# A change to a kernel

A Trainium2 kernel in Tile. Each change is traced through the code before it is run; then its result is given, and at the end why.

## The inputs

From the reference program:

~~~python
D_MODEL = 2048
BATCH = 1
SEQ = 256
DEPTH = 1
GRID_W = 64
CTX_LEN = 256
N_MOD = 9
D_FF = 5504
A_HEADS = 8
A_HEAD_DIM = 128
A_DIM = A_HEADS * A_HEAD_DIM
A_CHUNK = 128
ROWS_PER_CHUNK = A_CHUNK // GRID_W
SSD_HEADS = 16
SSD_HEAD_DIM = 64
SSD_DIM = SSD_HEADS * SSD_HEAD_DIM
SSD_GROUPS = 2
SSD_HPG = SSD_HEADS // SSD_GROUPS
SSD_STATE = 128
SSD_CHUNK = 128
CONV_W = 5
XBC_DIM = SSD_DIM + 2 * SSD_GROUPS * SSD_STATE
MIX_DIM = A_DIM + SSD_DIM
IN_COLS = 2 * A_DIM + SSD_DIM + XBC_DIM + 2 * SSD_HEADS
EPS = 1e-6
kernel_name = 'hybrid_gmlp_ssd_macaron_prefix_block'
_first_inputs = setup_inputs
_narrow_inputs = setup_inputs
~~~

The reference program's inputs, by name, type and shape:

~~~text
x: float32 [1, 256, 2048]
c: float32 [1, 2048]
ctx: float32 [1, 256, 2048]
c_ctx: float32 [2048]
w_mod: float32 [1, 2048, 18432]
b_mod: float32 [1, 18432]
norm_ffn1: float32 [1, 2048]
ffn1_w_gate: float32 [1, 2048, 5504]
ffn1_w_up: float32 [1, 2048, 5504]
ffn1_w_down: float32 [1, 5504, 2048]
norm_mix: float32 [1, 2048]
w_in: float32 [1, 2048, 4640]
conv_w: float32 [1, 5, 1536]
conv_b: float32 [1, 1536]
dt_bias: float32 [1, 2, 16]
a_log: float32 [1, 2, 16]
d_skip: float32 [1, 16]
ssd_norm_g: float32 [1, 1024]
gmlp_norm_g: float32 [1, 1024]
gmlp_norm_b: float32 [1, 1024]
gmlp_w_s: float32 [1, 8, 128, 128]
gmlp_b_s: float32 [1, 8, 128]
w_out: float32 [1, 2048, 2048]
norm_ffn2: float32 [1, 2048]
ffn2_w_gate: float32 [1, 2048, 5504]
ffn2_w_up: float32 [1, 2048, 5504]
ffn2_w_down: float32 [1, 5504, 2048]
norm_final: float32 [2048]
~~~

## The kernel

This version passes the check below. Parts that the changes do not touch are left out, as marked.

~~~python
from collections import deque
from contextlib import ExitStack
import concourse.bass as bass
import concourse.tile as tile
from concourse import mybir
from concourse.masks import make_identity
from concourse._compat import with_exitstack
F32 = mybir.dt.float32
F32R = mybir.dt.float32r
AF = mybir.ActivationFunctionType
ALU = mybir.AluOpType
PSUM = bass.MemoryType.PSUM
P = 128
D = 2048
KT = D // P
KP = KT // 2
DFF = 5504
FT = DFF // P
TX = 256
T = 512
A_DIM = 1024
SSD = 1024
NH = 16
EPS = 1e-6
O1 = 2048
O2 = 3072
O3 = 4608
NSLOT = 70
EARLY = 10
@with_exitstack
def tile_block(ctx: ExitStack, tc: tile.TileContext, a, out: bass.AP):
    nc = tc.nc
    cp = ctx.enter_context(tc.tile_pool(name="cp", bufs=1))
    sp = ctx.enter_context(tc.tile_pool(name="sp", bufs=NSLOT))
    rp = ctx.enter_context(tc.tile_pool(name="rp", bufs=7))
    wp = ctx.enter_context(tc.tile_pool(name="wp", bufs=3))
    gp = ctx.enter_context(tc.tile_pool(name="gp", bufs=4, space=PSUM))
    dp = ctx.enter_context(tc.tile_pool(name="dp", bufs=2, space=PSUM))
    mp = ctx.enter_context(tc.tile_pool(name="mp", bufs=2, space=PSUM))
    count = [0]
    def uid(s):
        count[0] += 1
        return f"{s}_{count[0]}"
    def slot(shape, dt=F32, n="s"):
        return sp.tile(shape, dt, tag="slot", name=uid(n))
    def const(shape, n, dt=F32):
        return cp.tile(shape, dt, tag=n, name=n)
    def small(t, src):
        nc.gpsimd.dma_start(t, src)
    def raw(shape, src):
        t = rp.tile(shape, F32, tag="raw", name=uid("raw"))
        nc.sync.dma_start(t, src)
        return t
    def split(src, shape):
        hi = wp.tile(shape, F32R, tag="hi", name=uid("hi"))
        lo = wp.tile(shape, F32R, tag="lo", name=uid("lo"))
        a = nc.scalar.copy(hi, src)
        b = nc.vector.tensor_tensor(lo, src, hi.bitcast(F32), op=ALU.subtract)
        if pinned[0]:
            pinned[0] -= 1
            tc.keep_in_program_order(a)
            tc.keep_in_program_order(b)
        return hi, lo
    pinned = [0]
    def loaded(shape, src):
        return lambda: split(raw(shape, src), shape)
    def loaded1(w, k0, nk, c0, n):
        def f():
            return parts_of(raw([P, nk, n], krows(w, k0, nk, c0, n)), nk, n)
        return f
    def parts_of(wr, nk, n):
        res = []
        for i in range(nk):
            h, l = slot([P, n], F32R, n="wh"), slot([P, n], F32R, n="wl")
            nc.scalar.copy(h, wr[:, i, :])
            nc.vector.tensor_tensor(l, wr[:, i, :], h.bitcast(F32), op=ALU.subtract)
            res.append((h, l))
        return res
    def bank():
        return gp.tile([P, 512], F32, tag="gu", name=uid("gu"))
    def dbank():
        return dp.tile([P, 512], F32, tag="dn", name=uid("dn"))
    def mbank():
        return mp.tile([P, 512], F32, tag="mi", name=uid("mi"))
    def mm3(ps, w, x, first, last):
        wh, wl = w
        xh, xl = x
        nc.tensor.matmul(ps, lhsT=wh, rhs=xh, start=first, stop=False)
        nc.tensor.matmul(ps, lhsT=wh, rhs=xl, start=False, stop=False)
        nc.tensor.matmul(ps, lhsT=wl, rhs=xh, start=False, stop=last)
    def krows(w, k0, nk, c0, n):
        return w[k0 * P:(k0 + nk) * P, c0:c0 + n].rearrange("(k p) n -> p k n", p=P)
    tt = nc.vector.tensor_tensor
    stt = nc.vector.scalar_tensor_tensor
    ts = nc.vector.tensor_scalar
    act = nc.scalar.activation
    ptt = nc.gpsimd.tensor_tensor
    bias_bc = const([P, 32], "bias_bc")
    small(bias_bc, a["dt_bias"].rearrange("o d h -> o (d h)").partition_broadcast(P))
    alog_bc = const([P, 32], "alog_bc")
    small(alog_bc, a["a_log"].rearrange("o d h -> o (d h)").partition_broadcast(P))
    dsk = const([P, NH], "dsk")
    small(dsk, a["d_skip"].partition_broadcast(P))
    cv = const([P, 2, KT], "cv")
    nc.sync.dma_start(cv[:, 0, :], a["c"].rearrange("b (p j) -> (b p) j", j=KT))
    nc.sync.dma_start(cv[:, 1, :], a["c_ctx"].rearrange("(p j) -> p j", j=KT))
    v1 = slot([P, P], n="v1")
    v2 = slot([P, P], n="v2")
    v3 = slot([P, P], n="v3")
    off = {}
    n1 = 0
    vectors = []
    for n, k in (("norm_ffn1", 16), ("norm_mix", 16), ("norm_ffn2", 16), ("conv_b", 12)):
        vectors.append((v1[n1:n1 + k, :], a[n].rearrange("o (r q) -> (o r) q", q=P)))
        off[n] = n1
        n1 += k
    vectors.append((v1[n1:n1 + 8, :], a["gmlp_b_s"].rearrange("o h q -> (o h) q")))
    off["gmlp_b_s"] = n1
    n1 += 8
    vectors.append((v2[0:60, :], a["conv_w"].rearrange("o w (r q) -> (o w r) q", q=P)))
    bm = a["b_mod"].rearrange("o (r q) -> (o r) q", q=P)
    vectors.append((v2[60:76, :], bm[128:144, :]))
    vectors.append((v3, bm[0:128, :]))
    xin = {}
    for q in range(4):
        for i in range(4):
            t = slot([P, 512], n="xin")
            src = (a["x"] if i < 2 else a["ctx"])[0]
            nc.sync.dma_start(t, src[(i % 2) * P:(i % 2 + 1) * P, q * 512:(q + 1) * 512])
            xin[i, q] = t
            if q and vectors and i % 2:
                nc.sync.dma_start(*vectors.pop(0))
    for dst, src in vectors:
        nc.sync.dma_start(dst, src)
    ident = const([P, P], "ident")
    make_identity(nc, ident)
    ones = const([P, P], "ones")
    nc.gpsimd.memset(ones, 1.0)
    sc = const([P, KT, 32], "sc")
    nc.gpsimd.memset(sc, 0.0)
    act(sc[:, :, 0:2].rearrange("p j v -> p v j"), cv, AF.Silu)
    def mask(n, step, mult, op):
        m = const([P, P], n)
        nc.gpsimd.affine_select(
            out=m, in_=ones, compare_op=op, fill=0.0, base=0,
            pattern=[[step, P]], channel_multiplier=mult,
        )
        return m
    LE = mask("LE", 1, -1, ALU.is_ge)
    LT = mask("LT", 1, -1, ALU.is_gt)
    GE = mask("GE", -1, 1, ALU.is_ge)
    GT = mask("GT", -1, 1, ALU.is_gt)
    tasks = []
    side = deque()
    credit = [0.0]
    def add(load, mm, steps=0, budget=0.0):
        tasks.append([load, mm, [], steps, budget])
    def then(f):
        tasks[-1][2].append(f)
    def work(budget):
        credit[0] = min(credit[0], 3.0) + budget
        while side and credit[0] > 0:
            cost, f = side.popleft()
            credit[0] -= cost
            f()
    def staged(items, lag=1):
        for t in range(len(items) + lag * (max(len(i) for i in items) - 1)):
            for j in range(len(items)):
                if j <= t and (t - j) % lag == 0 and (t - j) // lag < len(items[j]):
                    side.append(items[j][(t - j) // lag])
    def run():
        ready = deque()
        n = 0
        for t in range(len(tasks)):
            while n < len(tasks) and n <= t + 2:
                ready.append(tasks[n][0] and tasks[n][0]())
                n += 1
            load, mm, after, steps, budget = tasks[t]
            mm(ready.popleft())
            for f in after:
                f()
            step(steps)
            work(budget)
    XT = [slot([P, 2, TX], n="xt") for _ in range(KP)]
    XC = [slot([P, 2, TX], n="xc") for _ in range(KP)]
    def xpair(kp, v):
        return (XT if v == 0 else XC)[kp]
    def xcol(k, v):
        return xpair(k // 2, v)[:, k % 2, :]
    def rstd(r, src, n):
        ts(r, src, 1.0 / n, EPS, op0=ALU.mult, op1=ALU.add)
        act(r, r, AF.Sqrt)
        nc.vector.reciprocal(r, r)
    root_of_one = const([P, 1], "root_of_one")
    def root_table():
        tc.keep_in_program_order(act(root_of_one, ones[:, 0:1], AF.Sqrt))
    def rstd_rows(sums, nt):
        st = {}
        def total():
            ps = mbank()
            for j, pieces in enumerate(sums()):
                for i, x in enumerate(pieces):
                    nc.tensor.matmul(ps[:, j:j + 1], lhsT=x, rhs=ones[:, 0:1], start=(i == 0), stop=(i == len(pieces) - 1))
            st["ps"] = ps
        def root():
            r = slot([P, nt], n="r")
            rstd(r, st["ps"][:, 0:nt], D)
            dg = st["dg"] = slot([P, nt, P], n="dg")
            tt(dg, ident.unsqueeze(1).broadcast_to([P, nt, P]), r.unsqueeze(2).broadcast_to([P, nt, P]), op=ALU.mult)
        def spread():
            ps = mbank()
            nc.tensor.matmul(ps[:, 0:nt * P], lhsT=ones, rhs=st["dg"], start=True, stop=True)
            R = st["R"] = slot([P, nt * P], n="R")
            nc.scalar.copy(R, ps[:, 0:nt * P])
        return st, [(0.0, total), (1.0, root), (0.0, spread)]
    acc = []
    for kp in range(KP):
        for v in range(2):
            ps = bank()
            for k in range(2):
                for i in range(2):
                    kx = 2 * kp + k
                    nc.tensor.transpose(ps[:, k * TX + i * P:k * TX + (i + 1) * P],
                                        xin[2 * v + i, kx // 4][:, (kx % 4) * P:(kx % 4 + 1) * P], ident)
            x = xpair(kp, v)
            (nc.vector.tensor_copy if kp % 2 == 0 or v == 0 else nc.scalar.copy)(x, ps.rearrange("p (k t) -> p k t", k=2))
            sq = slot([P, 2, TX], n="sq")
            act(sq, x, AF.Square)
            if kp == 0:
                acc.append(sq)
            else:
                (ptt if v else tt)(acc[v], acc[v], sq, op=ALU.add)
    hh, hl = [], []
    def h_new():
        hh.clear()
        hl.clear()
        for _ in range(KT):
            hh.append(slot([P, T], F32R, n="hh"))
            hl.append(slot([P, T], F32R, n="hl"))
    def modulated(kp, vs, R, G, S, mul):
        st = {}
        a0, a1 = vs[0] * TX, (vs[-1] + 1) * TX
        def scale():
            for v in vs:
                st[v] = slot([P, 2, TX], n="xr")
                mul(st[v], xpair(kp, v), R(v).unsqueeze(1).broadcast_to([P, 2, TX]), op=ALU.mult)
        def affine():
            for i in range(2):
                k = 2 * kp + i
                t = st["t", i] = slot([P, a1 - a0], n="t")
                for v in vs:
                    act(t[:, v * TX - a0:(v + 1) * TX - a0], st[v][:, i, :], AF.Identity, scale=G(k, v), bias=S(k, v))
        def parts():
            for i in range(2):
                k = 2 * kp + i
                t, h = st["t", i], hh[k][:, a0:a1]
                nc.vector.tensor_copy(h, t)
                tt(hl[k][:, a0:a1], t, h.bitcast(F32), op=ALU.subtract)
        return [(0.0, scale), (0.1, affine), (1.06 * len(vs), parts)]
    vt = const([P, 272], "vt")
    def small_turn():
        vps = mbank()
        nc.tensor.transpose(vps[:, 0:n1], v1[0:n1, :], ident[0:n1, 0:n1])
        nc.tensor.transpose(vps[:, 128:204], v2[0:76, :], ident[0:76, 0:76])
        nc.tensor.transpose(vps[:, 256:384], v3, ident)
        nc.vector.tensor_copy(vt[:, 0:n1], vps[:, 0:n1])
        nc.vector.tensor_copy(vt[:, n1:n1 + 76], vps[:, 128:204])
        nc.vector.tensor_copy(vt[:, n1 + 76:], vps[:, 256:384])
    def vec(n, j, k=1):
        return vt[:, off[n] + j:off[n] + j + k]
    def convw(w, j):
        return vt[:, n1 + w * 12 + j:n1 + w * 12 + j + 1]
    def bmod(part, t, n):
        s = part * KT + t
        s = n1 + 76 + s if s < 128 else n1 + 60 + s - 128
        return vt[:, s:s + n]
    wmod = a["w_mod"][0].rearrange("(p j) n -> p j n", j=KT)
    MOD = [const([P, KT, 2 if p_ < 5 else 1], f"mod{p_}") for p_ in range(9)]
    def mod_load(part, tp, j0):
        n0 = part * D + tp * 256
        return wmod[:, j0:j0 + 4, n0:n0 + 256]
    def gemv(ps, w, j0, pin=None):
        for i in range(4):
            mm = nc.tensor.matmul(
                ps[32 * i:32 * i + 32, :], lhsT=sc[:, j0 + i, :], rhs=w(i),
                start=(j0 == 0), stop=(j0 == KT - 4),
            )
            if pin:
                pin(mm)
    def mod_take(ps, parts):
        st = {}
        def copy():
            st["m"] = slot([P, 512], n="m")
            nc.vector.tensor_copy(st["m"], ps)
        def turn():
            pt = mbank()
            for i in range(4):
                nc.tensor.transpose(pt[:, i * P:(i + 1) * P], st["m"][:, i * P:(i + 1) * P], ident)
            for i, (part, tp) in enumerate(parts):
                dst = MOD[part][:, 2 * tp:2 * tp + 2, :]
                nc.vector.tensor_reduce(
                    out=dst,
                    in_=pt[:, i * 256:(i + 1) * 256].rearrange("p (t g w) -> p t w g", g=4, w=32)[:, :, 0:2, :],
                    axis=mybir.AxisListType.X, op=ALU.add,
                )
                tt(dst, dst, bmod(part, 2 * tp, 2).unsqueeze(2).broadcast_to([P, 2, 2]), op=ALU.add)
        return copy, turn
    def scale_of(part, n, k0=0, k1=KT):
        m = MOD[part][:, k0:k1, :]
        stt(m, m, 1.0, vec(n, k0, k1 - k0).unsqueeze(2).broadcast_to([P, k1 - k0, m.shape[2]]),
            op0=ALU.add, op1=ALU.mult)
    def column(part):
        return lambda k, v: MOD[part][:, k, v:v + 1]
    def background():
        late = deque()
        for tp in range(0, KP, 2):
            ps = mbank()
            parts = ((2, tp), (2, tp + 1))
            for i in range(2):
                for j0 in range(0, KT, 4):
                    w = raw([P, 4, 256], mod_load(2, tp + i, j0))
                    gemv(ps[:, i * 256:(i + 1) * 256], lambda x: w[:, x, :], j0)
                    if late:
                        late.popleft()()
                    yield
            copy, turn = mod_take(ps, parts)
            copy()
            late.append(turn)
        late.popleft()()
        ts(MOD[2], MOD[2], 0.5, None, op0=ALU.mult)
        def close(accs, dst, bias):
            st = {}
            def total():
                ps = mbank()
                for g in range(4):
                    nc.tensor.matmul(ps[32 * g:32 * g + 32, :], lhsT=ones[:, 0:32], rhs=accs[g], start=True, stop=True)
                st["m"] = slot([P, 512], n="m")
                nc.scalar.copy(st["m"], ps)
            def turn():
                pt = mbank()
                for i in range(4):
                    nc.tensor.transpose(pt[:, i * P:(i + 1) * P], st["m"][:, i * P:(i + 1) * P], ident)
                tt(dst, pt.rearrange("p (t g w) -> p g t w", g=4, w=32)[:, :, :, 0], bias, op=ALU.add)
            return total, turn
        for p_ in (3, 4, 6, 7, 5, 8):
            nv = 2 if p_ < 5 else 1
            for q0 in range(0, 4, 4 // nv):
                accs = []
                for q in range(q0, q0 + 4 // nv):
                    acc = [slot([P, 512], n="macc") for _ in range(nv)]
                    accs += acc
                    n0 = p_ * D + q * 512
                    for j0 in range(0, KT, 2):
                        w = raw([P, 2, 512], wmod[:, j0:j0 + 2, n0:n0 + 512])
                        for i in range(2):
                            for v in range(nv):
                                s = sc[:, j0 + i, v:v + 1]
                                if j0 + i == 0:
                                    ts(acc[v], w[:, 0, :], s, None, op0=ALU.mult)
                                else:
                                    stt(acc[v], w[:, i, :], s, acc[v], op0=ALU.mult, op1=ALU.add)
                        if late:
                            late.popleft()()
                        yield
                if nv == 1:
                    dst = MOD[p_][:, :, 0].rearrange("p (g t) -> p g t", g=4)
                    bias = bmod(p_, 0, KT).rearrange("p (g t) -> p g t", g=4)
                else:
                    dst = MOD[p_][:, 4 * q0:4 * q0 + 8, :].rearrange("p (c t) v -> p c v t", c=2)
                    bias = bmod(p_, 4 * q0, 8).rearrange("p (c t) -> p c t", c=2).unsqueeze(2).broadcast_to([P, 2, 2, 4])
                    dst, bias = dst, bias
                late.extend(close(accs, dst, bias))
        while late:
            late.popleft()()
        ts(MOD[8], MOD[8], 0.5, None, op0=ALU.mult)
        scale_of(4, "norm_mix")
        scale_of(7, "norm_ffn2")
    bg = background()
    def step(n=1):
        for _ in range(n):
            next(bg, None)
    wg, wu, wd = (a["ffn1_w_" + n][0] for n in ("gate", "up", "down"))
    h_new()
    N0 = 3
    def first_mods(kp):
        ps = mbank()
        def piece(i, part, j0):
            w = raw([P, 4, 256], mod_load(part, kp, j0))
            return lambda: gemv(ps[:, i * 256:(i + 1) * 256], lambda x: w[:, x, :], j0, tc.keep_in_program_order)
        pieces = [piece(i, part, j0) for i, part in enumerate((1, 0)) for j0 in range(0, KT, 4)]
        return pieces, mod_take(ps, ((1, kp), (0, kp)))
    def first_mods_now(kp):
        pieces, take = first_mods(kp)
        for f in pieces:
            f()
        return take
    take = first_mods_now(0)
    R0, pieces = rstd_rows(lambda: [[acc[j // 2][:, i, (j % 2) * P:(j % 2 + 1) * P] for i in range(2)] for j in range(4)], 4)
    def first_h(kp, take, copied=False):
        scale, affine, parts = modulated(
            kp, (0, 1), lambda v: R0["R"][:, v * TX:(v + 1) * TX], column(1), column(0), ptt)
        if not copied:
            take[0]()
        scale[1]()
        take[1]()
        scale_of(1, "norm_ffn1", 2 * kp, 2 * kp + 2)
        affine[1]()
        parts[1]()
    pieces[0][1]()
    small_turn()
    for cost, f in pieces[1:]:
        f()
    first_h(0, take)
    first_h(1, first_mods_now(1))
    g0 = []
    def first_cols(kp, n, w):
        def mm(hl_):
            hi, lo = hl_
            if not g0:
                g0.extend([bank() for _ in range(4)] + [dbank() for _ in range(2)])
            for i in range(2):
                k = 2 * kp + i
                for t in range(N0):
                    c = slice(t * P, (t + 1) * P)
                    mm3(g0[n * N0 + t], (hi[:, i, c], lo[:, i, c]), (hh[k], hl[k]), k == 0, k == KT - 1)
                    for f in between.get((kp, n, i * N0 + t), ()):
                        f()
        def before(hl_):
            if n == 0 and kp + 2 < KP:
                weave(kp)
            mm(hl_)
        add(loaded([P, 2, N0 * P], krows(w, 2 * kp, 2, 0, N0 * P)), before)
    between = {}
    def weave(kp):
        pieces, take = first_mods(kp + 2)
        for j, f in enumerate(pieces):
            at = [0, 1, 3, 4, 6, 7, 9, 10][j]
            between.setdefault((kp, at // 6, at % 6), []).append(f)
        between.setdefault((kp, 1, 5), []).append(take[0])
        between.setdefault((kp + 1, 0, 1), []).append(lambda: first_h(kp + 2, take, True))
    def gated(dst, g, u):
        s = slot([P, T], n="sg")
        act(s, g, AF.Silu)
        tt(s, s, u, op=ALU.mult)
        h = slot([P, T], F32R, n="ah")
        l = slot([P, T], F32R, n="al")
        nc.scalar.copy(h, s)
        tt(l, s, h.bitcast(F32), op=ALU.subtract)
        dst.append((h, l))
    for kp in range(KP):
        for n, w in enumerate((wg, wu)):
            first_cols(kp, n, w)
    def pair(m, dst, steps):
        ps = {}
        def unit(n, w, k0):
            def mm(hl_):
                hi, lo = hl_
                if k0 == 0:
                    ps[n] = [bank(), bank()]
                for i in range(4):
                    k = k0 + i
                    for t in range(2):
                        c = slice(t * P, (t + 1) * P)
                        mm3(ps[n][t], (hi[:, i, c], lo[:, i, c]), (hh[k], hl[k]), k == 0, k == KT - 1)
            add(loaded([P, 4, 256], krows(w, k0, 4, m * P, 256)), mm, steps)
        for n, w in enumerate((wg, wu)):
            for k0 in range(0, KT, 4):
                unit(n, w, k0)
        for t in range(2):
            then(lambda t=t: gated(dst, ps[0][t], ps[1][t]))
    def down(m0, n, act_t, vs, after=lambda dg: None, steps=1, budget=0.0):
        a0, a1 = vs[0] * TX, (vs[-1] + 1) * TX
        def fold(d, ps):
            for v in vs:
                x = xcol(d, v)
                stt(x, ps[:, v * TX:(v + 1) * TX], MOD[2][:, d, v:v + 1], x, op0=ALU.mult, op1=ALU.add)
        def unit(dg, st, f0, fn):
            def mm(hl_):
                hi, lo = hl_
                if f0 == 0:
                    st.extend([(dbank if dg % 2 else bank)() for _ in range(2)])
                for dd in range(2):
                    c = slice(dd * P, (dd + 1) * P)
                    for i in range(fn):
                        f = f0 + i
                        h, l = act_t[f]
                        mm3(st[dd][:, a0:a1], (hi[:, i, c], lo[:, i, c]), (h[:, a0:a1], l[:, a0:a1]), f == 0, f == n - 1)
            add(loaded([P, fn, 256], krows(wd, m0 + f0, fn, dg * 256, 256)), mm, steps, budget)
        for dg in range(KP):
            st = []
            for f0 in range(0, n, 4):
                unit(dg, st, f0, min(4, n - f0))
            for dd in range(2):
                then(lambda dg=dg, dd=dd, st=st: fold(2 * dg + dd, st[dd]))
            then(lambda dg=dg: after(dg))
    def mixer_norm(v):
        st = {}
        def squares(kp):
            sq = slot([P, 2, TX], n="sq")
            act(sq, xpair(kp, v), AF.Square)
            if kp == 0:
                st["acc"] = sq
            else:
                tt(st["acc"], st["acc"], sq, op=ALU.add)
        def chain():
            R, pieces = rstd_rows(lambda: [[st["acc"][:, i, j * P:(j + 1) * P] for i in range(2)] for j in range(2)], 2)
            side.extend(pieces)
            staged([modulated(kp, (v,), lambda _: R["R"], column(4), column(3), ptt) for kp in range(KP)])
        return squares, chain
    m = 0
    chunks = [7, 8, 8, 6, 6, 8]
    for ci, n in enumerate(chunks):
        m0 = m
        act_t = []
        if m == 0:
            for t in range(N0):
                then(lambda t=t, dst=act_t: gated(dst, g0[t], g0[N0 + t]))
            m = N0
        while m < m0 + n:
            pair(m, act_t, 2 if ci == 0 else 1)
            m += 2
        if ci < len(chunks) - 1:
            down(m0, n, act_t, (0, 1))
    then(lambda: [None for _ in bg])
    then(root_table)
    for v in range(2):
        squares, chain = mixer_norm(v)
        down(m0, n, act_t, (v,), squares, 0, 0.7)
        if v == 0:
            then(h_new)
        then(lambda: work(1000))
        then(chain)
    win = a["w_in"][0]
    def tok_block(w, r0, c0, n, lh, ll, ks, pss, new, budget=2.0, lag=0):
        late = deque()
        nk = len(ks)
        def mms(idx, hi, lo, c):
            cs = slice(c * P, (c + 1) * P)
            k = ks[idx]
            mm3(pss[c][:, 0:n], (lh(k)[:, cs], ll(k)[:, cs]), (hi, lo), idx == 0, idx == nk - 1)
        def flush(cnt):
            while late and cnt:
                mms(*late.popleft())
                cnt -= 1
        def unit(u, un):
            def mm(hl_):
                if u == 0:
                    pss.extend([new() for _ in range(2)])
                if not lag:
                    hi, lo = hl_
                    hl_ = [(hi[:, i, :], lo[:, i, :]) for i in range(un)]
                for i in range(un):
                    mms(u + i, *hl_[i], 0)
                    late.append((u + i, *hl_[i], 1))
                    if len(late) > lag:
                        flush(1)
            add(loaded1(w, r0 + ks[u], un, c0, n) if lag else loaded([P, un, n], krows(w, r0 + ks[u], un, c0, n)),
                mm, 0, budget)
        for u in range(0, nk, 2):
            unit(u, min(2, nk - u))
        return flush
    KS = list(range(KT))
    hk = (lambda k: hh[k]), (lambda k: hl[k])
    def proj(c0, func, n, dst):
        pss = []
        tok_block(win, 0, c0, 512, hk[0], hk[1], KS, pss, bank)
        def take(c):
            t = slot([P, 512], n=n)
            act(t, pss[c], func)
            dst.append(t)
        for c in range(2):
            then(lambda c=c: take(c))
    zs = {0: [], 1: []}
    proj(O1, AF.Silu, "zs", zs[0])
    then(lambda: work(1000))
    pbc = []
    def bc_unit(k):
        def mm(hl_):
            hi, lo = hl_
            if k == 0:
                pbc.extend([bank()[:, 0:w] for w in (T, T, TX, TX)] + [dbank()[0:32, :]])
            for t, (ps, w) in enumerate(zip(pbc, (T, T, TX, TX, T))):
                c = slice(t * P, t * P + ps.shape[0])
                mm3(ps, (hi[:, c], lo[:, c]), (hh[k][:, 0:w], hl[k][:, 0:w]), k == 0, k == KT - 1)
        add(loaded([P, 544], win[k * P:(k + 1) * P, O2 + 8 * P:O3 + 32]), mm, 0, 1.9)
    for k in range(KT):
        bc_unit(k)
    sgb = []
    DT = const([P, 4, 32], "DT")
    AA = const([P, 4, 32], "AA")
    EX = const([P, 4, 96], "EX")
    DTE = const([P, 4, 32], "DTE")
    def dt_chain():
        st = {}
        def take():
            st["dts"] = slot([32, T], n="dts")
            nc.vector.tensor_copy(st["dts"], pbc[4])
            act(alog_bc, alog_bc, AF.Exp)
        def turn():
            pt = mbank()
            for i in range(4):
                nc.tensor.transpose(pt[:, i * 32:(i + 1) * 32], st["dts"][:, i * P:(i + 1) * P], ident[0:32, 0:32])
            xb = st["xb"] = slot([P, 4, 32], n="xb")
            tt(xb, pt[:, 0:P].rearrange("p (i h) -> p i h", h=32), bias_bc.unsqueeze(1).broadcast_to([P, 4, 32]), op=ALU.add)
            ee = st["ee"] = slot([P, 4, 32], n="ee")
            act(ee, xb, AF.Abs)
            act(ee, ee, AF.Exp, scale=-1.0)
        def plus():
            xb, ee = st["xb"], st["ee"]
            uu = slot([P, 4, 32], n="uu")
            ts(uu, ee, 1.0, None, op0=ALU.add)
            act(DT, uu, AF.Ln)
            cr = slot([P, 4, 32], n="cr")
            ts(cr, uu, -1.0, None, op0=ALU.add)
            tt(cr, ee, cr, op=ALU.subtract)
            nc.vector.reciprocal(uu, uu)
            tt(cr, cr, uu, op=ALU.mult)
            ts(xb, xb, 0.0, None, op0=ALU.max)
            tt(cr, cr, xb, op=ALU.add)
            tt(DT, DT, cr, op=ALU.add)
            stt(AA, DT, -1.0, alog_bc.unsqueeze(1).broadcast_to([P, 4, 32]), op0=ALU.mult, op1=ALU.mult)
        def sums():
            pe = mbank().rearrange("p (i c) -> p i c", i=4)
            af, ab = AA[:, :, 0:16], AA[:, :, 16:32]
            for o, w, m_, r_ in ((0, 16, GT, af), (16, 16, LT, ab), (64, 16, LE, af), (80, 16, GE, ab), (32, 32, ones, AA)):
                nc.tensor.matmul(pe[:, :, o:o + w], lhsT=m_, rhs=r_, start=True, stop=True)
            act(EX, pe[:, :, 0:96], AF.Exp)
            tt(DTE, DT, EX[:, :, 0:32], op=ALU.mult)
        return [(0.6, take), (0.4, turn), (2.4, plus), (0.2, sums)]
    def hb(v, n=8, w=64):
        return v.unsqueeze(2).broadcast_to([P, n, w])
    def dec(s, c, d, g):
        o = 32 + d * 16 + g * 8
        return hb(EX[:, s * 2 + c, o:o + 8])
# ... lines 635 to 640 left out
    BT = slot([P, 2, TX], n="BT")
    CT = slot([P, 2, TX], n="CT")
    def conv(j, pss, n):
        ns = 1 if j >= 10 else 2
        x, y = slot([P, ns, TX], n="cx"), slot([P, ns, TX], n="cy")
        def take():
            nc.scalar.copy(x, pss[n].rearrange("p (s t) -> p s t", s=ns))
            act(y, x, AF.Identity, scale=convw(2, j), bias=vec("conv_b", j))
        def taps():
            for q in (0, 1, 3, 4):
                o = q - 2
                d0, d1 = max(0, -o), TX - max(0, o)
                stt(y[:, :, d0:d1], x[:, :, d0 + o:d1 + o], convw(q, j), y[:, :, d0:d1], op0=ALU.mult, op1=ALU.add)
            if j >= 10:
                act(CT[:, j - 10, :], y[:, 0, :], AF.Silu)
                return
            if j >= 8:
                act(BT[:, j - 8, :], y[:, 0, :], AF.Silu)
            act(y, y, AF.Silu)
        def turn():
            pt = mbank()
            for i in range(4):
                nc.tensor.transpose(pt[:, i * P:(i + 1) * P], y[:, i // 2, (i % 2) * P:(i % 2 + 1) * P], ident)
            for i in range(4):
                s, c = i // 2, i % 2
                if j >= 8:
                    dst = btm[s][:, c, (j - 8) * P:(j - 7) * P]
                else:
                    dst = xtm[s, c, j // 4][:, (j % 4) * P:(j % 4 + 1) * P]
                (nc.vector.tensor_copy if i % 2 else nc.scalar.copy)(dst, pt[:, i * P:(i + 1) * P])
        return [(0.0, take), (2.4 if ns == 2 else 1.3, taps)] + ([(0.5, turn)] if j < 10 else [])
    def bc_side():
        c = [conv(8 + i, pbc, i) for i in range(4)]
        d = dt_chain()
        staged([c[2], c[3], c[0], c[1], d])
    then(bc_side)
    def x_block(j0, budget):
        pss = []
        def unit(k0):
            def mm(hl_):
                hi, lo = hl_
                if k0 == 0:
                    pss.extend([bank() for _ in range(4)])
                for i in range(2):
                    k = k0 + i
                    for t in range(4):
                        c = slice(t * P, (t + 1) * P)
                        mm3(pss[t], (hi[:, i, c], lo[:, i, c]), (hh[k], hl[k]), k == 0, k == KT - 1)
            add(loaded([P, 2, 512], krows(win, k0, 2, O2 + j0 * P, 512)), mm, 0, budget)
# ... lines 690 to 692 left out
    def h3(t):
        return t.rearrange("p (h e) -> p h e", h=8)
    prev = {}
    def states(d, g):
        c1, c2 = (0, 1) if d == 0 else (1, 0)
        xw, ps = {}, {}
        def weigh(s, c):
            def f():
                xw[s, c] = slot([P, 512], n="xw")
                ptt(h3(xw[s, c]), h3(xtm[s, c, g]),
                    hb(DTE[:, s * 2 + c, d * 16 + g * 8:d * 16 + g * 8 + 8]), op=ALU.mult)
            return f
        def mm(s, c):
            ps[s, c] = dbank()
            nc.tensor.matmul(ps[s, c], lhsT=btm[s][:, c, g * P:(g + 1) * P], rhs=xw[s, c], start=True, stop=True)
        def s1():
            mm(1, c1)
            h = prev[c1, d, g] = slot([P, 512], n="h")
            tt(h3(h), h3(ps[1, c1]), dec(1, c2, d, g), op=ALU.mult)
        def s2():
            mm(1, c2)
            h = prev[c1, d, g]
            tt(h, h, ps[1, c2], op=ALU.add)
        def s3():
            mm(0, c1)
            q = prev[c2, d, g] = slot([P, 512], n="q")
            tt(h3(q), h3(prev[c1, d, g]), dec(0, c1, d, g), op=ALU.mult)
            tt(q, q, ps[0, c1], op=ALU.add)
        return [[(0.2, weigh(1, c1)), (0.7, s1)], [(0.2, weigh(1, c2)), (0.7, s2)], [(0.2, weigh(0, c1)), (1.3, s3)]]
    cbt = {}
    def cbs():
        cb = mbank().rearrange("p (i q) -> p i q", i=4)
        for c in range(2):
            for g in range(2):
                cs = slice(c * P, (c + 1) * P)
                nc.tensor.matmul(cb[:, c * 2 + g, :], lhsT=BT[:, g, cs], rhs=CT[:, g, cs], start=True, stop=True)
        for n, m_ in (("U", LE), ("L", GE)):
            cbt[n] = slot([P, 4, P], n="cb")
            tt(cbt[n], cb, m_.unsqueeze(1).broadcast_to([P, 4, P]), op=ALU.mult)
    ys = {}
    mix = {}
    def heads(c, g):
        st = {}
        def ramps(hq):
            def f():
                h0 = g * 8 + hq * 4
                rf, rb = slot([P, 4, P], n="rf"), slot([P, 4, P], n="rb")
                tt(rf, LE.unsqueeze(1).broadcast_to([P, 4, P]), hb(AA[:, c, h0:h0 + 4], 4, P), op=ALU.mult)
                ptt(rb, GE.unsqueeze(1).broadcast_to([P, 4, P]), hb(AA[:, c, 16 + h0:20 + h0], 4, P), op=ALU.mult)
                st["r", hq] = rf, rb
            return f
        def decays(hq):
            def f():
                h0 = g * 8 + hq * 4
                rf, rb = st["r", hq]
                sg = mbank()
                nc.tensor.matmul(sg, lhsT=GT, rhs=rf, start=True, stop=False)
                nc.tensor.matmul(sg, lhsT=LT, rhs=rb, start=False, stop=True)
                es, w3 = slot([P, 4, P], n="es"), slot([P, 4, P], n="w3")
                act(es, sg.rearrange("p (h q) -> p h q", h=4), AF.Exp)
                for h in range(4):
                    ts(w3[:, h, :], cbt["U"][:, c * 2 + g, :], DT[:, c, h0 + h:h0 + h + 1], None, op0=ALU.mult)
                    stt(w3[:, h, :], cbt["L"][:, c * 2 + g, :], DT[:, c, 16 + h0 + h:17 + h0 + h], w3[:, h, :],
                        op0=ALU.mult, op1=ALU.add)
                st["w", hq] = es, w3
            return f
        def diag(hq):
            def f():
                es, w3 = st["w", hq]
                tt(w3, w3, es, op=ALU.mult)
                if hq == 0:
                    st["y"] = dbank()
                for h in range(4):
                    e = (hq * 4 + h) * 64
                    nc.tensor.matmul(st["y"][:, e:e + 64], lhsT=w3[:, h, :], rhs=xtm[0, c, g][:, e:e + 64],
                                     start=True, stop=True)
            return f
        def skip():
            y = ys[c, g] = slot([P, 512], n="y")
            ptt(h3(y), h3(xtm[0, c, g]), hb(dsk[:, g * 8:g * 8 + 8]), op=ALU.mult)
        def add():
            tt(ys[c, g], ys[c, g], st["y"], op=ALU.add)
        def off(d):
            def f():
                y = ys[c, g]
                cs = slice(c * P, (c + 1) * P)
                po = mbank()
                nc.tensor.matmul(po, lhsT=CT[:, g, cs], rhs=prev[c, d, g], start=True, stop=True)
                t2 = slot([P, 512], n="t2")
                o = 64 + d * 16 + g * 8
                tt(h3(t2), h3(po), hb(EX[:, c, o:o + 8]), op=ALU.mult)
                ptt(y, y, t2, op=ALU.add)
            return f
        def norm():
            y = ys[c, g]
            ptt(y, y, zs[g][c], op=ALU.mult)
            jk = slot([P, 512], n="jk")
            st["ss"] = slot([P, 1], n="ss")
            act(jk, y, AF.Square, accum_out=st["ss"])
        def norm2():
            rstd(st["ss"], st["ss"], 512)
            stt(ys[c, g], ys[c, g], st["ss"], sgb[g], op0=ALU.mult, op1=ALU.mult)
# ... lines 795 to 797 left out
    def to_feat(key, srcs):
        items = []
        for i in range(0, 4, 2):
            def f(i=i):
                pt = mbank()
                for k in range(2):
                    for c in range(2):
                        nc.tensor.transpose(pt[:, k * TX + c * P:k * TX + (c + 1) * P],
                                            srcs()[c][:, (i + k) * P:(i + k + 1) * P], ident)
                p3 = pt.rearrange("p (k t) -> p k t", k=2)
                h = slot([P, 2, TX], F32R, n="mixh")
                l = slot([P, 2, TX], F32R, n="mixl")
                nc.scalar.copy(h, p3)
                tt(l, p3, h.bitcast(F32), op=ALU.subtract)
                mix[key * 2 + i // 2] = h, l
            items.append((0.7, f))
        return items
    def group_gain(g):
        sgb.append(slot([P, 512], n="sgbc"))
        small(sgb[g], a["ssd_norm_g"][:, g * 512:(g + 1) * 512].partition_broadcast(P))
    def ssd(g):
        side.append((0.0, lambda: group_gain(g)))
        staged([i for d in range(2) for i in states(d, g)])
        n0, n1_ = heads(0, g), heads(1, g)
        staged(n0[0] + n1_[0])
        staged([n0[1], n1_[1]])
    def ssd_out(g):
        side.extend(to_feat(2 + g, lambda: [ys[0, g], ys[1, g]]))
# ... lines 826 to 828 left out
    def gate_weights(q):
        st = {}
        def load():
            st["w"] = slot([P, 4, P], n="wsr")
            small(st["w"], a["gmlp_w_s"][0, q * 4:q * 4 + 4].rearrange("h q k -> q h k"))
        def turn():
            pt = mbank()
            for i in range(4):
                nc.tensor.transpose(pt[:, i * P:(i + 1) * P], st["w"][:, i, :], ident)
            wsT.append(slot([P, 4, P], n="wsT"))
            nc.scalar.copy(wsT[q], pt.rearrange("p (i q) -> p i q", i=4))
        return [(1.0, load), (0.0, turn)]
    def v_norm(c):
        mv, rs = slot([P, 2], n="mv"), slot([P, 1], n="rs")
        def stats():
            st = slot([P, 2, 6], n="st")
            for q in range(2):
                nc.vector.bn_stats(st[:, q, :], v_[q][c])
            nc.vector.bn_aggr(mv, st.rearrange("p a b -> p (a b)"))
            rstd(rs, mv[:, 1:2], 1)
        def centre():
            for q in range(2):
                ts(v_[q][c], v_[q][c], mv[:, 0:1], rs, op0=ALU.subtract, op1=ALU.mult)
        return [(1.5, stats), (0.7, centre)]
    def v_affine(q):
        ws = {}
        def load():
            for n in ("gmlp_norm_g", "gmlp_norm_b"):
                ws[n] = slot([P, 512], n="gbc")
                small(ws[n], a[n][:, q * 512:(q + 1) * 512].partition_broadcast(P))
        def f():
            for n, op in (("gmlp_norm_g", ALU.mult), ("gmlp_norm_b", ALU.add)):
                for c in range(2):
                    ptt(v_[q][c], v_[q][c], ws[n], op=op)
        return [(0.5, load), (0.3, f)]
    def gate_heads(q, c):
        st = {}
        def mm():
            st["ps"] = mbank()
            for i in range(4):
                nc.tensor.matmul(st["ps"][:, i * P:(i + 1) * P], lhsT=wsT[q][:, i, :],
                                 rhs=v_[q][c][:, i * P:(i + 1) * P], start=True, stop=True)
        def gate():
            for i in range(4):
                x = u_[q][c][:, i * P:(i + 1) * P]
                stt(x, st["ps"][:, i * P:(i + 1) * P], vec("gmlp_b_s", q * 4 + i), x, op0=ALU.add, op1=ALU.mult)
        return [(0.0, mm), (1.0, gate)]
    def gmlp_side():
        staged([v_norm(c) for c in range(2)])
        staged([gate_weights(q) for q in range(2)])
        staged([v_affine(q) for q in range(2)])
    def u_side(q):
        staged([gate_heads(q, c) for c in range(2)])
        side.extend(to_feat(q, lambda: u_[q]))
# ... lines 883 to 896 left out
    Y = {}
    def residual(q, i):
        def f():
            pt = mbank()
            for k in range(4):
                nc.tensor.transpose(pt[:, k * P:(k + 1) * P], xcol(q * 4 + k, 0)[:, i * P:(i + 1) * P], ident)
            Y[i, q] = slot([P, 512], n="Y")
            nc.scalar.copy(Y[i, q], pt)
        return f
    grows = {}
    def gate_row(part, q):
        dg = slot([P, 4, P], n="dg")
        ptt(dg, ident.unsqueeze(1).broadcast_to([P, 4, P]),
            MOD[part][:, 4 * q:4 * q + 4, :].broadcast_to([P, 4, P]), op=ALU.mult)
        ps = mbank()
        nc.tensor.matmul(ps, lhsT=ones, rhs=dg, start=True, stop=True)
        grows[part, q] = slot([P, 512], n="grow")
        nc.scalar.copy(grows[part, q], ps)
    def rows(part, q):
        side.append((0.1, lambda: gate_row(part, q)))
    def residuals():
        for q in range(4):
            rows(5, q)
            side.extend([(0.1, residual(q, i)) for i in range(2)])
# ... lines 921 to 925 left out
    def row_rstd(i):
        sr = slot([P, 1], n="sr")
        nc.vector.tensor_reduce(out=sr, in_=ssq[i], axis=mybir.AxisListType.X, op=ALU.add)
        rstd(sr, sr, D)
        return sr
    h2 = [[], []]
    def ffn2_norm(i):
        st = {}
        cs = slice(i * P, (i + 1) * P)
        def start():
            if not h2[0]:
                for x, n in zip(h2, ("hh", "hl")):
                    x.extend(slot([P, 2, TX], F32R, n=n) for _ in range(KP))
            sr = row_rstd(i)
            for q in range(4):
                st[q] = slot([P, 512], n="xr")
                ts(st[q], Y[i, q], sr, None, op0=ALU.mult)
        def turn(q):
            pt = mbank()
            for k in range(4):
                nc.tensor.transpose(pt[:, k * P:(k + 1) * P], st[q][:, k * P:(k + 1) * P], ident)
            t = st["t", q] = slot([P, 4, P], n="t")
            for k in range(4):
                kx = q * 4 + k
                act(t[:, k, :], pt[:, k * P:(k + 1) * P], AF.Identity, scale=MOD[7][:, kx, :], bias=MOD[6][:, kx, :])
        def parts(q):
            t = st["t", q]
            for k in range(0, 4, 2):
                kk = q * 2 + k // 2
                h = h2[0][kk][:, :, cs]
                nc.vector.tensor_copy(h, t[:, k:k + 2, :])
                tt(h2[1][kk][:, :, cs], t[:, k:k + 2, :], h.bitcast(F32), op=ALU.subtract)
        return start, turn, parts
    def mixed_out(pss, q, i):
        t = slot([P, 512], n="t5")
        tt(t, pss[i], grows[5, q], op=ALU.mult)
        tt(Y[i, q], Y[i, q], t, op=ALU.add)
        jk = slot([P, 512], n="jk")
        act(jk, Y[i, q], AF.Square, accum_out=ssq[i][:, q:q + 1])
    N2 = [ffn2_norm(i) for i in range(2)]
    for q in range(4):
        pss = []
        flush = tok_block(a["w_out"][0], 0, q * 512, 512, *mixed, order, pss, bank, 4.0 if q < 2 else 1.3, 16 if q == 3 else 0)
        if q < 3:
            for i in range(2):
# ... lines 971 to 973 left out
    F = {}
# ... lines 975 to 977 left out
    def gain_rows():
        for q in range(4):
            rows(8, q)
            nf.append(slot([P, 512], n="nf"))
            small(nf[q], a["norm_final"][q * 512:(q + 1) * 512].unsqueeze(0).partition_broadcast(P))
    def silu(pg, srcs, n):
        for c in range(2):
            s = slot([P, 512], n="sg")
            act(s[:, 0:n], pg[c][:, 0:n], AF.Silu)
            srcs.append(s)
    def gate_up(pu, srcs, n):
        for c in range(2):
            s = srcs[c][:, 0:n]
            tt(s, s, pu[c][:, 0:n], op=ALU.mult)
    def transposed(srcs, n):
        for t0 in range(0, n // P, 2):
            tn = min(2, n // P - t0)
            pt = mbank()
            for k in range(tn):
                for c in range(2):
# ... lines 998 to 1005 left out
    def accumulate(pss, q, first):
        for i in range(2):
            if first:
                F[i, q] = slot([P, 512], n="F")
                nc.scalar.copy(F[i, q], pss[i])
            else:
                tt(F[i, q], F[i, q], pss[i], op=ALU.add)
    def down2(m0, n):
        for q in range(4):
            pss = []
            tok_block(wd, m0, q * 512, 512, lambda k: acts[m0 + k][0], lambda k: acts[m0 + k][1],
                      list(range(n)), pss, dbank if q % 2 else bank)
            then(lambda pss=pss, q=q: accumulate(pss, q, m0 == 0))
            if m0 == 32:
                then(lambda q=q: prepare(q))
    wr, wg0, pg0 = [], [], []
    def fetch(u):
        wr.append(raw([P, 2, 512], krows(wg, 2 * u, 2, 0, 512)))
    def cut(u):
        wg0.extend(parts_of(wr[u], 2, 512))
    def gate0(c, k0, k1):
        for k in range(k0, k1):
            if k == 0:
                pg0.append(bank())
            h, l = (x(k)[:, c * P:(c + 1) * P] for x in h2p)
            mm3(pg0[c], (h, l), wg0[k], k == 0, k == KT - 1)
    def start2(i):
        mixed_out(pss, 3, i)
        N2[i][0]()
    def turn2(i, q):
        N2[i][1](q)
    def parts2(i, q):
        N2[i][2](q)
# ... lines 1039 to 1049 left out
    for b, n in enumerate(blocks):
# ... lines 1051 to 1053 left out
        else:
            tok_block(wg, 0, b * 512, n, *h2p, KS, pg, bank)
            tasks[len(tasks) - 5][2].append(lambda srcs=srcs, n=blocks[b - 1]: transposed(srcs, n))
        srcs = []
# ... lines 1058 to 1060 left out
        if b % 2 == 0 and 0 < b < 10:
            down2(done, 8)
            done += 8
        tok_block(wu, 0, b * 512, n, *h2p, KS, pu, bank)
        then(lambda pu=pu, srcs=srcs, n=n: gate_up(pu, srcs, n))
    then(root_table)
# ... lines 1067 to 1071 left out
    def prepare(q):
        for i in range(2):
            ptt(F[i, q], F[i, q], grows[8, q], op=ALU.mult)
            ptt(Y[i, q], Y[i, q], F[i, q], op=ALU.add)
    def last_mm(q, i, k):
        cs = slice(i * P, (i + 1) * P)
        if k == 0:
            psl[q, i] = (dbank if q % 2 else bank)()
        h, l = acts[done + k]
        mm3(psl[q, i], (h[:, cs], l[:, cs]), ws[q, k], k == 0, k == 2)
    def last_out(q, i):
        y = Y[i, q]
        tt(F[i, q], psl[q, i], grows[8, q], op=ALU.mult)
        tt(y, y, F[i, q], op=ALU.add)
        jk = slot([P, 512], n="jk")
        act(jk, y, AF.Square, accum_out=ssq[i][:, q:q + 1])
        if q < 3:
            ptt(y, y, nf[q], op=ALU.mult)
    def finish(i):
        sr = row_rstd(i)
        for q in (0, 3, 1, 2):
            o = slot([P, 512], n="o")
            if q == 3:
                nc.vector.scalar_tensor_tensor(o, Y[i, q], sr, nf[q], op0=ALU.mult, op1=ALU.mult)
            elif q == 2:
                ts(o, Y[i, q], sr, None, op0=ALU.mult)
            else:
                act(o, Y[i, q], AF.Identity, scale=sr)
            nc.sync.dma_start(out[0, i * P:(i + 1) * P, q * 512:(q + 1) * 512], o)
    units = [(q, k0, nk, loaded1(wd, done + k0, nk, q * 512, 512)) for q in range(4) for k0, nk in ((0, 2), (2, 1))]
    def early(us):
        for q, k0, nk, load in us:
            for x, p in enumerate(load()):
                ws[q, k0 + x] = p
# ... lines 1106 to 1109 left out
            def mm(_, q=q, k0=k0, nk=nk):
                for x in range(nk):
                    last_mm(q, 0, k0 + x)
# ... lines 1113 to 1115 left out
        add(None, lambda _, q=q: [last_mm(q, 1, k) for k in range(3)])
# ... lines 1117 to 1121 left out
_INS = [
# ... lines 1123 to 1127 left out
def kernel(**inputs):
# ... lines 1129 to 1135 left out
    for name in _INS:
        v = _np.ascontiguousarray(inputs[name])
        arrays[f"in_{name}_dram"] = v
        args[name] = nc.dram_tensor(f"in_{name}_dram", v.shape, _mybir.dt.from_np(v.dtype), kind="ExternalInput").ap()
    out = nc.dram_tensor("out_0_dram", (1, TX, D), F32, kind="ExternalOutput").ap()
# ... lines 1141 to 1145 left out
~~~

## The check

Each version is built for the chip and then run in the instruction-level simulator with its race detector on. The run must end, and the outputs must be finite and agree with the reference within bounds. A version can fail by a data race, a semaphore race, a deadlock, NaN or inf, wrong values, a read of memory that it has not written, or a refusal by the build. The simulator fills memory that was never written with NaN and refuses most reads of bytes that still belong to an earlier tile. Tile gives a tile its slot at its first write; tiles of one tag take their slots in the order in which the code first writes them, while other ready work may be reordered; a deadlock over slots is found when the kernel is built.

## Change 1, to the kernel above

~~~diff
--- before.py
+++ after.py
@@ -194,10 +194,10 @@
     root_of_one = const([P, 1], "root_of_one")
     def root_table():
         tc.keep_in_program_order(act(root_of_one, ones[:, 0:1], AF.Sqrt))
-    def rstd_rows(sums, nt):
+    def rstd_rows(sums, nt, new=mbank):
         st = {}
         def total():
-            ps = mbank()
+            ps = new()
             for j, pieces in enumerate(sums()):
                 for i, x in enumerate(pieces):
                     nc.tensor.matmul(ps[:, j:j + 1], lhsT=x, rhs=ones[:, 0:1], start=(i == 0), stop=(i == len(pieces) - 1))
@@ -208,7 +208,7 @@
             dg = st["dg"] = slot([P, nt, P], n="dg")
             tt(dg, ident.unsqueeze(1).broadcast_to([P, nt, P]), r.unsqueeze(2).broadcast_to([P, nt, P]), op=ALU.mult)
         def spread():
-            ps = mbank()
+            ps = new()
             nc.tensor.matmul(ps[:, 0:nt * P], lhsT=ones, rhs=st["dg"], start=True, stop=True)
             R = st["R"] = slot([P, nt * P], n="R")
             nc.scalar.copy(R, ps[:, 0:nt * P])
@@ -259,7 +259,7 @@
         return [(0.0, scale), (0.1, affine), (1.06 * len(vs), parts)]
     vt = const([P, 272], "vt")
     def small_turn():
-        vps = mbank()
+        vps = bank()
         nc.tensor.transpose(vps[:, 0:n1], v1[0:n1, :], ident[0:n1, 0:n1])
         nc.tensor.transpose(vps[:, 128:204], v2[0:76, :], ident[0:76, 0:76])
         nc.tensor.transpose(vps[:, 256:384], v3, ident)
@@ -389,13 +389,8 @@
             return lambda: gemv(ps[:, i * 256:(i + 1) * 256], lambda x: w[:, x, :], j0, tc.keep_in_program_order)
         pieces = [piece(i, part, j0) for i, part in enumerate((1, 0)) for j0 in range(0, KT, 4)]
         return pieces, mod_take(ps, ((1, kp), (0, kp)))
-    def first_mods_now(kp):
-        pieces, take = first_mods(kp)
-        for f in pieces:
-            f()
-        return take
-    take = first_mods_now(0)
-    R0, pieces = rstd_rows(lambda: [[acc[j // 2][:, i, (j % 2) * P:(j % 2 + 1) * P] for i in range(2)] for j in range(4)], 4)
+    mods = [first_mods(kp) for kp in range(2)]
+    R0, pieces = rstd_rows(lambda: [[acc[j // 2][:, i, (j % 2) * P:(j % 2 + 1) * P] for i in range(2)] for j in range(4)], 4, dbank)
     def first_h(kp, take, copied=False):
         scale, affine, parts = modulated(
             kp, (0, 1), lambda v: R0["R"][:, v * TX:(v + 1) * TX], column(1), column(0), ptt)
@@ -406,12 +401,9 @@
         scale_of(1, "norm_ffn1", 2 * kp, 2 * kp + 2)
         affine[1]()
         parts[1]()
-    pieces[0][1]()
-    small_turn()
-    for cost, f in pieces[1:]:
+    (total, root, spread), (m0, take0), (m1, take1) = [f for _, f in pieces], *mods
+    for f in (*m0[:5], total, *m0[5:], small_turn, root, *m1[:1], spread, *m1[1:2], lambda: first_h(0, take0), *m1[2:], take1[0]):
         f()
-    first_h(0, take)
-    first_h(1, first_mods_now(1))
     g0 = []
     def first_cols(kp, n, w):
         def mm(hl_):
@@ -430,7 +422,7 @@
                 weave(kp)
             mm(hl_)
         add(loaded([P, 2, N0 * P], krows(w, 2 * kp, 2, 0, N0 * P)), before)
-    between = {}
+    between = {(0, 0, 1): [lambda: first_h(1, take1, True)]}
     def weave(kp):
         pieces, take = first_mods(kp + 2)
         for j, f in enumerate(pieces):
~~~

### Trace

1. The hunks, in order.
 - `rstd_rows(sums, nt, new=mbank)`: `total` and `spread` take their PSUM tile from `new()`.
 - `small_turn`: `vps` moves from tag "mi" (pool mp, 2) to "gu" (pool gp, 4).
 - Prologue: `first_mods_now` goes; `mods` builds both `first_mods` at once (16 "raw" tiles, two "mi" tiles); R0 gets `dbank` (tag "dn", 2 slots).
 - New running order over m0, total, small_turn, root, m1, spread, `first_h(0, take0)`, `take1[0]`.
 - `between` starts with `(0, 0, 1): [lambda: first_h(1, take1, True)]`.

2. Names. `(total, root, spread), (m0, take0), (m1, take1) = [f for _, f in pieces], *mods` has three right-hand items: a list of three functions and two pairs `(pieces, take)`. `rstd_rows` returns three (cost, f) items, so the unpacking fits. `m0` is bound again at `m0 = m` in the chunk loop. Does a stored closure read it? The gemv lambdas capture `w`, `ps`, `i`, `j0`; `down` has its own parameter `m0`. The late lambda in `between` reads `take1`, which no printed line rebinds. `mbank` is defined before the default uses it, and the other printed caller, `mixer_norm`, passes two arguments and keeps it.

3. Writers before readers in the new order.
 - m0[0..4], then `total` sets `st["ps"]`; m0[5..7] finish ps0.
 - `small_turn` fills `vt`; `root` reads `st["ps"]` and sets `st["dg"]`.
 - m1[0], then `spread` reads `st["dg"]` and sets `st["R"]`; m1[1].
 - `first_h(0, take0)`: `take0[0]` copies ps0 (all 8 pieces done), `scale` reads `R0["R"]` (set), `take0[1]` reads `bmod` from `vt` (set), `scale_of` reads `vec("norm_ffn1", ...)` (set).
 - m1[2..7], then `take1[0]` copies ps1, complete by then.
 Every read is traced after its write, so Tile has the dependency.

4. "raw", 7 slots. `piece` calls `raw(...)` when the list is built, so DMAs 0 to 15 are traced before the first gemv. Is that a deadlock? DMA 7 needs slot 0, released by the gemv of m0[0]. As operands that gemv needs only raw 0, `sc` and ps0. `sc` comes from `cv`, loaded much earlier on the same sync queue. DMA 8 (m1[0]) waits for m0[1]; DMA 12 (m1[4]) waits for m0[5]; DMA 15 (m1[7]) waits for m1[0].
 m0[5] may stand behind `total` on the PE. `total` needs acc, hence xin, whose DMAs are all issued before the raws. m1[0] may stand behind `small_turn`, which needs v1, v2, v3; the leftover `vectors` DMAs are also issued before the raws. Nothing that gemv k needs sits behind the DMA waiting for gemv k. The chain only runs forward.

5. The later raws: `run` at t = 0 traces loads 0, 1 and 2 (raws 16 to 18), then `weave(0)` adds the eight of m2. Raw 16 waits for m1[1], raw 18 for m1[3]. m1[2] follows `first_h(0)` in program order; does that need a raw beyond 15? Its inputs are ps0, R, vt, MOD and XT/XC, none of which needs another raw. The splits write wp tiles (3 per tag), three before the first `mm`, and their count is not altered. So the sync queue empties in order.

6. "mi", 2 slots. First writes in code order: ps0 at m0[0], ps1 at m1[0], then pt of `take0[1]`. The third needs a release: ps0's only reader, the copy `take0[0]`, is traced just before it and waits only for m0[7]. ps1 stays live through m1[7] and `take1[0]`, but pt uses the other slot. Could a pinned PE order close a loop? pt's transposes precede m1[2], and pt does not need ps1 released. With `total`, `small_turn` and `spread` still on this tag a third tile would have waited while ps0 and ps1 were held; the diff moves all three away.

7. "mi" in task 0. `before` calls `weave(0)`, and `between[(0, 0, 0)]` gets m2[0], which first writes ps2. `between[(0, 0, 1)]` then holds `first_h(1, take1, True)` followed by m2[1], since `setdefault` returns the existing list and appends. `first_h(1)` takes a pt. Live before: ps1 (released after `take1[0]`) and pt of take0 (released after its reduces). ps2 and pt1 fit in those two. Then ps3 is first written at (1, 0, 0), after ps2's copy at (0, 1, 5), and pt2 follows at (1, 0, 1). At most two are needed at once.

8. "dn", 2 slots. `total` writes the first, `spread` the second; readers are `rstd` and the `nc.scalar.copy` into R. g0 then takes two dbanks, at indices 4 and 5, first written by n = 1 (task 1). Both earlier tiles' readers precede that and depend on nothing from g0. "gu": 16 transposes in the acc loop, then `vps`, then four of g0. `vps` is read by three tensor_copy ops, which need only the transposes. Bank total stays 4 + 2 + 2 = 8.

9. PSUM accumulate bits. The PSUM page of the Trainium skill says a first matmul clears the bits of the whole bank over the quadrants it writes. Does `between` or the split m1 let one group open inside another? In ps1, part 1's four pieces (j0 = 0, 4, 8, 12) end before part 0's first starts, as `pieces` runs i = 0 then i = 1, and the gemvs are pinned. m1 is cut after [0] and [1], but the intervening `spread` and `turn` write other banks. `total` between m0[4] and m0[5] writes a dbank. `first_h(1)` inside task 0 transposes into an mi bank while g0 accumulates in gp/dp banks. In `total`, column j opens only after column j-1 closed, and no later column accumulates onto an earlier one.

10. When is `hh[2]`, `hh[3]` needed? `first_cols(1, 0)` is task 2, whose `mm` uses k = 2, 3. `first_h(1)` is called inside task 0's `mm` after the mm3 with i = 0, t = 1, since the key (0, 0, 1) is i * N0 + t = 1. Task 0 itself reads only hh[0], hh[1], written by `first_h(0)`. `copied=True` skips `take[0]`, and `take1[0]` ran in the prologue, so `st["m"]` exists for the turn. hh[4], hh[5] come at (1, 0, 1), before task 4.

11. "slot", 70. Live after the acc loop: XT and XC 16, acc 2, v1 to v3, all xin released. Then m, r, dg, R, two xr, two t, four hh/hl and the second m: far below 70. The earlier peak, with xin, XT/XC, 3 v and a few sq, is before the change's region. The second `m` lives a little longer, across the start of task 0.

12. Operand legality: the tile shape is [P, 512] F32 for bank, dbank and mbank alike, so each slice (0:4, 0:512, 0:384) stays within 2 KiB. Engines reading these PSUM tiles are Vector and Scalar; `ptt` on GpSimd reads only R and XT/XC in SBUF. The new order adds no GpSimd access to PSUM.

13. Weighing: the riskiest new point is the set of 16 raw loads traced before any gemv on 7 slots, beside two "mi" accumulators live together. The first closes because each waiting DMA k needs only gemv k-7, whose inputs come earlier. The second closes because `take0[0]` frees ps0 ahead of pt. The remaining doubt is how pinning combines with slot waits. No fault was found, so a pass is expected.

Verdict before the run: it passes the check (chance of passing: 88 in 100).

### Result

The version passed the check.

## Why change 1 passed

A near version deadlocked:

~~~text
DeadlockException: Deadlock detected!
Tile mi_122_439 (needed by I-440, InstMatmult from kernel.py::212) is waiting for a slot of tag 'mi' of pool 'mp' (bufs=2); all of that tag's slots are held by mi_100_347, mi_109_364.
Tile raw_143_517 (needed by I-518, InstDMACopy from kernel.py::52) is waiting for a slot of tag 'raw' of pool 'rp' (bufs=7); all of that tag's slots are held by raw_111_367, raw_112_369, raw_113_371, raw_114_373, raw_115_375, raw_116_377, raw_117_379.
If the tiles on a line above must be live at the same time, raise bufs= for their tag or give some of them another tag.
  line 1133, in kernel: with _tile.TileContext(nc) as tc:
~~~

From that version to this one:

~~~diff
--- before.py
+++ after.py
@@ -195,8 +195,8 @@
     def root_table():
         tc.keep_in_program_order(act(root_of_one, ones[:, 0:1], AF.Sqrt))
-    def rstd_rows(sums, nt):
+    def rstd_rows(sums, nt, new=mbank):
         st = {}
         def total():
-            ps = mbank()
+            ps = new()
             for j, pieces in enumerate(sums()):
                 for i, x in enumerate(pieces):
@@ -209,5 +209,5 @@
             tt(dg, ident.unsqueeze(1).broadcast_to([P, nt, P]), r.unsqueeze(2).broadcast_to([P, nt, P]), op=ALU.mult)
         def spread():
-            ps = mbank()
+            ps = new()
             nc.tensor.matmul(ps[:, 0:nt * P], lhsT=ones, rhs=st["dg"], start=True, stop=True)
             R = st["R"] = slot([P, nt * P], n="R")
@@ -260,5 +260,5 @@
     vt = const([P, 272], "vt")
     def small_turn():
-        vps = mbank()
+        vps = bank()
         nc.tensor.transpose(vps[:, 0:n1], v1[0:n1, :], ident[0:n1, 0:n1])
         nc.tensor.transpose(vps[:, 128:204], v2[0:76, :], ident[0:76, 0:76])
@@ -391,5 +391,5 @@
         return pieces, mod_take(ps, ((1, kp), (0, kp)))
     mods = [first_mods(kp) for kp in range(2)]
-    R0, pieces = rstd_rows(lambda: [[acc[j // 2][:, i, (j % 2) * P:(j % 2 + 1) * P] for i in range(2)] for j in range(4)], 4)
+    R0, pieces = rstd_rows(lambda: [[acc[j // 2][:, i, (j % 2) * P:(j % 2 + 1) * P] for i in range(2)] for j in range(4)], 4, dbank)
     def first_h(kp, take, copied=False):
         scale, affine, parts = modulated(
~~~

The easiest place to break was tag `mi`, two slots, once m1[0] runs before `first_h(0, take0)`: ps0 and ps1 are then held together.

The near version shows it. `kernel.py::212` is the matmul of `spread`. Counting `uid` calls, mi_100 is ps0, raws 101 to 108 follow, mi_109 is ps1, raws 110 to 117 follow; total 118, `vps` 119, r 120, dg 121 and spread's tile 122 come next. So `spread` waited for a slot held by ps0 and ps1. ps0 is freed only by `nc.vector.tensor_copy(st["m"], ps)`, which first-writes a "slot" tile behind R; R is written from spread's own PSUM. By the stated rule that one tag's tiles are first written in code order, the copy cannot go ahead. ps1 needs m1[1] to m1[7], coded and pinned later, so raw_111 to raw_117 stay held too.

Here `new=mbank` with `dbank` passed in, and `vps = bank()`, take `total`, `spread` and `small_turn` off the tag. `spread` uses the second "dn" slot, R is written, `take0[0]` frees ps0, and pt follows. Moving `dbank` to R0 alone would remove the cycle (not run).

On a chip. No chip run of this version is shown, and a pass in the simulator leaves that open.

The trace in hindsight. The forecast was right. Step 6 decided it: two accumulators live together, with `total`, `small_turn` and `spread` moved off "mi"; it even foresaw the near version's wait.

Step 6 is false in "waits only for m0[7]": the copy also first-writes `m` of tag "slot", so it follows R, hence `spread`. That missing link closes the near version's cycle.

Step 8 is false in "16 transposes in the acc loop": there are 16 `bank()` tiles of four transposes each, 64 in all.

The pass settles the doubt in step 13 about pinning with slot waits, as to the build. Step 2 looked for callers of `rstd_rows` and rebindings of `take1` in the printed lines only.

To carry over. When a reorder keeps two PSUM accumulators of a two-slot tag live together, list every tile of that tag first written before the first release, and check whether the releasing copy's own destination must queue, in its tag, behind a tile that needs the blocked one.
